# A change to a kernel

A Trainium2 kernel in raw Bass. Each change is traced through the code before it is run; then its result is given, and at the end why.

## The inputs

From the reference program:

~~~python
D_MODEL = 1024
BATCH = 1
SEQ = 512
DEPTH = 2
GRID_W = 64
CTX_LEN = 256
N_MIXERS = 4
EPS = 1e-6
ROPE_THETA = 10000.0
Q_BLOCK = 128
FNET_GROUPS = 8
FNET_GROUP_DIM = D_MODEL // FNET_GROUPS
DIFF_HEAD_DIM = 64
DIFF_HEADS = D_MODEL // (2 * DIFF_HEAD_DIM)
HGRN_EXPAND = 128
HGRN_HEADS = D_MODEL // HGRN_EXPAND
HGRN_HEAD_V = D_MODEL // HGRN_HEADS
HGRN_FORGET_DIM = HGRN_HEADS * HGRN_EXPAND
HGRN_CHUNK = 64
GQA_HEAD_DIM = 128
GQA_Q_HEADS = D_MODEL // GQA_HEAD_DIM
GQA_KV_HEADS = 2
GQA_GROUP = GQA_Q_HEADS // GQA_KV_HEADS
D_FF = -(-8 * D_MODEL // (3 * 256)) * 256
N_FNET_LAYERS = len(range(0, DEPTH, N_MIXERS))
N_DIFF_LAYERS = len(range(1, DEPTH, N_MIXERS))
N_HGRN_LAYERS = len(range(2, DEPTH, N_MIXERS))
N_GQA_LAYERS = len(range(3, DEPTH, N_MIXERS))
DEPTH_2 = 1
N_META = 16
CHUNK = 128
PAD = CHUNK - N_META
D_SSD = 2 * D_MODEL
SSD_HEAD_DIM = 64
H_SSD = D_SSD // SSD_HEAD_DIM
SSD_GROUPS = 4
D_STATE = 128
CONV_K = 4
H_ATT = 16
ATT_HEAD_DIM = 64
def setup_inputs(seed=0):
    out = dict(first_inputs(seed))
    for name, value in second_inputs(seed + 1).items():
        if name != "x":
            out[name + "_2"] = value
    return out
def setup_inputs(seed=0):
    import zlib
    import numpy as np
    out = dict(_drawn_inputs(seed))
    spreads = {}
    factors = {'fnet_b_out': 6.073, 'diff_q_gain': 8.0, 'diff_k_gain': 8.0, 'diff_subln_gain': 4.311}
    for name, (base, spread) in spreads.items():
        noise = np.random.default_rng([zlib.crc32(name.encode()), seed]).standard_normal(out[name].shape)
        drawn = base * np.exp(spread * noise) if base else spread * noise
        out[name] = __import__('jax').numpy.asarray(drawn.astype(out[name].dtype))
    for name, factor in factors.items():
        out[name] = (out[name] * factor).astype(out[name].dtype)
    return out
~~~

## The kernel

This version passes the check below. Parts that the changes do not touch are left out, as marked.

~~~python
from contextlib import ExitStack
import numpy as np
import concourse.bass as bass
from concourse import mybir
F32 = mybir.dt.float32
F32R = mybir.dt.float32r
ALU = mybir.AluOpType
ACT = mybir.ActivationFunctionType
AX = mybir.AxisListType
P = 128
D = 1024
KC = D // P
# ... lines 13 to 15 left out
F = 2816
FC = F // P
GROUPS = [(0, 8), (8, 16), (16, FC)]
# ... lines 19 to 25 left out
NR = 2
# ... lines 27 to 43 left out
    k[:, K_NEG:K_NEG + P] = np.where(i[None, :] > i[:, None], NEG, 0.0)
    a = 2 * np.pi * (np.outer(i, i) % P) / P
    k[:, K_DFT:K_DFT + P] = np.cos(a)
    k[:, K_DFT + P:K_DFT + 2 * P] = np.sin(a)
    row = np.repeat(np.arange(LAT // 64, dtype=np.float32), 64)
    col = np.tile(np.arange(64, dtype=np.float32), LAT // 64)
    nf = DH // 4
    inv = (np.float32(10000.0) ** (-np.arange(nf, dtype=np.float32) / np.float32(nf))).astype(np.float32)
    ang = np.concatenate([row[:, None] * inv, col[:, None] * inv], axis=-1).astype(np.float32).astype(np.float64).T
    k[:, K_COS:K_COS + LAT] = np.tile(np.cos(ang), (4, 1))
    k[:, K_SIN:K_SIN + LAT] = np.tile(np.concatenate([-np.sin(ang), np.sin(ang)]), (2, 1))
    def dft(n):
        j = np.arange(n)
        a = 2 * np.pi * (np.outer(j, j) % n) / n
        t = np.stack([np.cos(a), -np.sin(a)], axis=1) / np.sqrt(n * P)
        return np.ascontiguousarray(t.reshape(n // P, P, 2 * n).transpose(1, 0, 2).reshape(P, -1), np.float32)
    return k, dft(LAT), dft(CTX)
def stream_plan():
    plan = [("ada", 0, b) for b in range(8)]
    for g in range(KC):
        plan += [("ada", 0, 8 + 2 * g), ("ada", 0, 9 + 2 * g)]
    plan += [("fnet", cb) for cb in range(4)]
    for layer in range(2):
        for lo, hi in GROUPS:
            for c in range(lo, hi):
                plan += [("in", layer, c)] + ([("ada", 1, c)] if layer == 0 else [])
            for cb in range(4):
                plan += [("down", layer, lo, cb)] + ([("ada", 1, FC + cb)] if (layer, hi) == (0, FC) and cb < 2 else [])
        if layer == 0:
            plan += [(w, cb) for w in ("dk", "dq", "dv") for cb in range(4)]
            plan += [("dout", cb) for cb in range(4)]
    plan += [("z", 0, 0), ("z", 0, 1)]
    for g in range(SG):
        plan += [("bc", g), ("xs", g, 0), ("xs", g, 1)]
        plan += [("z", g + 1, j) for j in range(2) if g + 1 < SG] + [("ps", g, 0), ("ps", g, 1)]
    for f in range(4):
        plan += [("q", f), ("k", f), ("v", f), ("za", f)]
    for cb in range(4):
        plan += [("gs", cb), ("ga", cb), ("pa", cb)]
    plan += [("wo", cb) for cb in range(4)]
    return plan
def step_plan(plan):
    return [(key + (i,) if key[0] == "ps" else key) for key in plan if key[0] != "ada" for i in range(2 if key[0] == "ps" else 1)]
def kernel_body(nc, io, kt_d, dl_d, dc_d, xsave, out, dump=None, stage=99):
    PLAN = stream_plan()
    N_OF = {key: n for n, key in enumerate(PLAN)}
    STEPS = step_plan(PLAN)
    T_OF = {key: t for t, key in enumerate(STEPS)}
    SPLIT = [key for key in PLAN if key[0] != "ada"]
    S_OF = {key: n for n, key in enumerate(SPLIT)}
    w_ada, w_in2 = io["w_ada"], io["w_in_2"][0]
    def source(key):
        kind = key[0]
        if kind == "ada":
# ... lines 98 to 100 left out
        if kind == "down":
            _, layer, lo, cb = key
            return io["ffn_w_out"][layer], P * lo, dict(GROUPS)[lo] - lo, 256 * cb
# ... lines 104 to 116 left out
    with ExitStack() as ctx:
        here = [ctx]
        def sb(name, shape, dt=F32):
            return here[-1].enter_context(nc.sbuf_tensor(name, shape, dt))
        def sem(name):
            return ctx.enter_context(nc.semaphore(name))
        bank = [ctx.enter_context(nc.psum_tensor(f"bank{i}", [P, 512], F32)) for i in range(4, 8)]
        two = [ctx.enter_context(nc.psum_tensor(f"two{i}", [P, 1024], F32)) for i in range(2)]
        bank = [two[0][:, 0:512], two[0][:, 512:1024], two[1][:, 0:512], two[1][:, 512:1024]] + [b[:, :] for b in bank]
        kt = sb("kt", [P, N_K])
        ident, ones, blk = kt[:, K_ID:K_ID + P], kt[:, K_ONE:K_ONE + P], kt[:, K_BLK:K_BLK + P]
# ... lines 128 to 130 left out
        cond = sb("cond", [P, KC, 2])
        ada = [sb(f"ada{i}", [P, 48, 2]) for i in range(2)]
        mult = sb("mult", [P, 4, KC, 2])
# ... lines 134 to 136 left out
        wdtf = sb("wdtf", [P, KC, 48])
        wd = (sb("wdH", [P, KC, 48], F32R), sb("wdL", [P, KC, 48], F32R))
        bdtf = sb("bdtf", [P, 48])
        alog = sb("alog", [P, 32])
        dskip = sb("dskip", [P, 32])
        lamv = sb("lamv", [P, 4 * DH])
        lamt = sb("lamt", [P, DH])
        lams = sb("lams", [P, 8])
        ring = sb("ring", [P, NR, KC, 256])
        def apart(name, shape):
            return sb(name + "H", shape, F32R), sb(name + "L", shape, F32R)
        def phase():
            s = ExitStack()
            here.append(s)
            return s
        def leave():
            here.pop().close()
        phase()
        early = sb("early", [P, 4, KC, 256])
        leave()
# ... lines 157 to 162 stand in the diff
        phase()
        xraw = sb("xraw", [P, 6, D])
        mraw = sb("mraw", [META, D])
        rowA, rowB, rowC = sb("rowA", [N_A, P]), sb("rowB", [N_B, P]), sb("rowC", [N_C, P])
        leave()
        yT = apart("yT", [P, KC, ROWS])
        dftL = sb("dftL", [P, NT, 2, LAT])
        dftC = sb("dftC", [P, 2, 2, CTX])
        fa = sb("fa", [P, 6, 256])
        gb = sb("gb", [P, KC, 2])
        leave()
        phase()
        sq1, rstd1 = sb("sq1", [P, 2, ROWS]), sb("rstd1", [P, ROWS])
        h1 = apart("h1", [P, KC, ROWS])
        hid = apart("hid", [P, 8, ROWS])
        gateS = sb("gateS", [P, 2, ROWS])
        leave()
        phase()
        kT = sb("kT", [P, HEADS, ROWS])
        qT = sb("qT", [P, HEADS, LAT])
# ... lines 183 to 258 left out
        leave()
        leave()
        leave()
        phase()
        under = sb("under", [P, 6144])
        orow = sb("orow", [P, 4, D])
        xback = sb("xback", [P, KC, LAT])
        gpost = sb("gpost", [P, D])
        leave()
        s_load, s_tab, s_x = sem("s_load"), sem("s_tab"), sem("s_x")
        s_x2, s_dft, s_small = sem("s_x2"), sem("s_dft"), sem("s_small")
        ring_ready = [sem(f"ring_ready{i}") for i in range(NR + 4)]
        s_cols_t, s_cols = sem("s_cols_t"), sem("s_cols")
        s_cond, s_xt, s_xlat, s_xctx, s_meta_t, s_meta = sem("s_cond"), sem("s_xt"), sem("s_xlat"), sem("s_xctx"), sem("s_meta_t"), sem("s_meta")
        ada_done, ada_taken, s_mult = sem("ada_done"), sem("ada_taken"), sem("s_mult")
        n_sq, n_used, n_sum, n_ln, n_rstd, h_ready = sem("n_sq"), sem("n_used"), sem("n_sum"), sem("n_ln"), sem("n_rstd"), sem("h_ready")
        tile_done = sem("tile_done")
        f_a, f_acopy, f_y, f_ycopy = sem("f_a"), sem("f_acopy"), sem("f_y"), sem("f_ycopy")
        r_tmp, r_res = sem("r_tmp"), sem("r_res")
        g_silu, g_hid = sem("g_silu"), sem("g_hid")
# ... lines 279 to 284 stand in the diff
        e_full, e_hi, m_full, m_hi, b_yhi = (sem(x) for x in ("e_full", "e_hi", "m_full", "m_hi", "b_yhi"))
        f_ylo, a_of, a_ohi = sem("f_ylo"), sem("a_of"), sem("a_ohi")
        a_wtd = sem("a_wtd")
        k_sq, k_sum, k_rstd, k_norm, k_rot, k_done = sem("k_sq"), sem("k_sum"), sem("k_rstd"), sem("k_norm"), sem("k_rot"), sem("k_done")
        v_copy, v_copyd, s_lam, s_lamx = sem("v_copy"), sem("v_copyd"), sem("s_lam"), sem("s_lamx")
        a_s, a_max, a_exp, a_w, a_wt, a_wtc, a_pv, a_sq, a_ms, a_rs, a_o = (sem(x) for x in (
            "a_s", "a_max", "a_exp", "a_w", "a_wt", "a_wtc", "a_pv", "a_sq", "a_ms", "a_rs", "a_o"))
        (c_in, c_acc, c_out, c_t, c_tev, z_act, x_act, x_dve, m_gate, m_mix, o_act) = (sem(x) for x in (
            "c_in", "c_acc", "c_out", "c_t", "c_tev", "z_act", "x_act", "x_dve", "m_gate", "m_mix", "o_act"))
        (d_zero, d_raw, d_biased, d_u, d_w, d_ln, d_expa, d_adt, d_sums, d_dec, d_ct, d_cta) = (sem(x) for x in (
            "d_zero", "d_raw", "d_biased", "d_u", "d_w", "d_ln", "d_expa", "d_adt", "d_sums", "d_dec", "d_ct", "d_cta"))
        (p_lseg, p_xdt, p_xds, p_xd, e_seg, e_exp, e_cb, e_cbm, e_m, e_y, e_yoff, e_st, e_h, e_gated, e_ss, e_rs, e_un, e_t, e_tev) = (sem(x) for x in (
            "p_lseg", "p_xdt", "p_xds", "p_xd", "e_seg", "e_exp", "e_cb", "e_cbm", "e_m", "e_y", "e_yoff", "e_st", "e_h",
            "e_gated", "e_ss", "e_rs", "e_un", "e_t", "e_tev"))
        (b_one, b_k, b_q, b_s, b_max, b_exp, b_pt, b_pta, b_ptd, b_o, b_y, b_yt, b_ytev) = (sem(x) for x in (
            "b_one", "b_k", "b_q", "b_s", "b_max", "b_exp", "b_pt", "b_pta", "b_ptd", "b_o", "b_y", "b_yt", "b_ytev"))
        (o_ss, o_rs, o_xt, o_fin, s_out) = (sem(x) for x in ("o_ss", "o_rs", "o_xt", "o_fin", "s_out"))
        block = ctx.enter_context(nc.Block())
        class Chain:
            def __init__(self, eng, s):
                self.eng, self.s, self.n = eng, s, 0
            def __call__(self, ins):
                self.n += 1
# ... lines 308 to 316 stand in the diff
            kind = key[0]
            if kind == "fnet":
                return [(r_res, 2 * key[1] + 2)]
            if kind == "in":
                return [(g_full, FC * key[1] + key[2] + 1)]
            if kind == "down":
                _, layer, lo, cb = key
                return [(r_res, (8, 40)[layer] + 8 * [a for a, _ in GROUPS].index(lo) + 2 * cb + 2)]
            if kind == "dout":
                return [(r_res, 32 + 2 * key[1] + 2)]
            if kind in ("dk", "dq"):
                return [(k_norm, (8 if kind == "dq" else 0) + 2 * key[1] + 2)]
            if kind == "dv":
                return [(v_copy, key[1] + 1), (v_copyd, key[1] + 1)]
            if kind in ("bc", "xs"):
                return [(c_in, conv_tile(key, 1) + 1)]
            if kind == "ps":
                return [(m_ps, 4 * key[1] + 2 * key[2] + key[3] + 1)]
            if kind == "z":
                return [(z_act, 2 * key[1] + key[2] + 1)]
            if kind in ("q", "k", "v"):
                i = 3 * key[1] + "qkv".index(kind) + 1
# ... lines 339 to 354 left out
        def slot_of(n):
            return n % (NR + 4) if n < EARLY else (n - EARLY) % NR
        def slot(n):
            i = slot_of(n)
            return ring[:, i] if i < NR else early[:, i - NR]
        def before_in_slot(n):
            return max((m for m in range(n) if slot_of(m) == slot_of(n)), default=None)
        def last_tile(key):
            return 2 * T_OF[key + (1,) if key[0] == "ps" else key] + 2
        def arrived(n):
            return sum(32 if PLAN[m][0] in ("in", "bc") else 16 for m in range(n + 1) if slot_of(m) == slot_of(n))
        def split_block(n):
            key = SPLIT[n]
            kc = source(key)[2] if key[0] not in ("in", "bc", "ps") else KC
            return slot(N_OF[key])[:, 0:kc], wH[:, n % NS, 0:kc], wL[:, n % NS, 0:kc]
        @block.sync
        def _(sp):
# ... lines 372 to 374 left out
            def stream(n):
                key = PLAN[n]
                before = before_in_slot(n)
                if before is not None:
                    sp.wait_ge(*blocks_used(PLAN[before]))
                to, ready = slot(n), ring_ready[slot_of(n)]
# ... lines 381 to 404 left out
            end = {0: N_OF[("in", 0, 0)], 1: N_OF[("dk", 0)], 2: N_OF[("in", 1, 0)], 3: N_OF[("z", 0, 0)]}.get(stage, len(PLAN))
            end += {0: 3, 1: 2, 2: 3, 3: 0}.get(stage, 0)
            for n in range(8, end):
                stream(n)
                if n == N_OF[("z", 0, 1)]:
# ... lines 410 to 413 left out
            elif stage == 1:
                sp.wait_ge(r_res, 8 + 24)
            elif stage == 2:
                sp.wait_ge(r_res, 8 + 24 + 8)
            elif stage == 3:
                sp.wait_ge(r_res, 8 + 24 + 8 + 24)
            sp.wait_ge(s_small, 112)
            if stage < 4:
                sp.dma_start(dump, xT[:].rearrange("p c r -> p (c r)")).then_inc(s_dump, 16)
                sp.dma_start(out[0, 0:P, :], kt[:, 0:D]).then_inc(s_dump, 16)
                sp.wait_ge(s_dump, 32)
                return
            sp.wait_ge(x_out, 16)
            sp.wait_ge(tile_done, 2 * T_OF[("pa", 3)] + 2)
            sp.dma_start(xback[:], xsave).then_inc(x_back, 16)
            sp.wait_ge(e_tev, 16)
            sp.dma_start(gpost[:], io["norm_post_2"].broadcast_to([P, D])).then_inc(o_post, 16)
            for i in range(NT):
                sp.wait_ge(o_fin, 2 * i + 2)
                sp.dma_start(out[0, i * P:(i + 1) * P, :], orow[:, i, :]).then_inc(s_out, 16)
# ... lines 434 to 445 stand in the diff
                pe.wait_ge(ring_ready[slot_of(n)], arrived(n))
                return slot(n)
            def begin(key):
                t = step[0]
                assert STEPS[t] == key, (STEPS[t], key)
                step[0] += 1
                if t >= 2:
                    for w in banks_read(t - 2):
                        pe.wait_ge(*w)
                return t % 2
            def tile(s, half, parts, extra):
                n = len(parts)
                for i, (w, r, wait) in enumerate(parts):
                    if wait is not None:
                        pe.wait_ge(*wait)
                    m = nc.tensor.matmul(bank[3 * s + half], w, r[:, 0:LAT], start=i == 0, stop=i == n - 1)
                if extra:
                    for i, (w, r, _) in enumerate(parts):
                        m = nc.tensor.matmul(bank[3 * s + 2][:, 256 * half:256 * half + extra], w,
                                             r[:, LAT:LAT + extra], start=i == 0, stop=i == n - 1)
                m.then_inc(tile_done, 1)
            def exact(w, a, n, c, wait=None, first=0):
                parts = []
                for k in range(n):
                    on = (wait[0], wait[1] + k + 1) if wait else None
                    parts += [(w[0][:, k, c:c + P], a[0][:, k, :], on), (w[0][:, k, c:c + P], a[1][:, k, :], None),
                              (w[1][:, k, c:c + P], a[0][:, k, :], None)]
                return parts
# ... lines 474 to 485 stand in the diff
                for kc in range(KC):
                    pe.wait_ge(n_sq, NORM_SQ[i] + kc + 1)
                    for a, b, half in halves(with_ctx):
                        m = nc.tensor.matmul(bank[6 + half][:, 0:b - a], ones, sq[:, kc % 2, a:b],
                                             start=kc == 0, stop=kc == KC - 1)
                    m.then_inc(n_used, 1)
            pe.wait_ge(s_load, 16)
            pe.wait_ge(s_tab, 16 * 13)
            nc.tensor.transpose(bank[0][:, 0:N_A], rowA[:, :], kt[0:N_A, K_ID:K_ID + N_A]).then_inc(s_cols_t, 1)
            nc.tensor.transpose(bank[1][:, 0:N_B], rowB[:, :], kt[0:N_B, K_ID:K_ID + N_B]).then_inc(s_cols_t, 1)
            nc.tensor.transpose(bank[2][:, 0:N_C], rowC[:, :], kt[0:N_C, K_ID:K_ID + N_C]).then_inc(s_cols_t, 1)
            pe.wait_ge(s_cond, 2)
            pe.wait_ge(s_x, 64)
            pe.wait_ge(s_x2, 48)
            pe.wait_ge(s_cols, 3)
            for kc in range(KC):
                if kc >= 2:
                    pe.wait_ge(s_xlat, kc - 1)
                    pe.wait_ge(s_xctx, kc - 1)
                for i in range(NT):
                    nc.tensor.transpose(bank[3 * (kc % 2)][:, i * P:(i + 1) * P], xraw[:, i, kc * P:(kc + 1) * P], ident)
                for i in range(2):
                    m = nc.tensor.transpose(bank[3 * (kc % 2) + 2][:, i * P:(i + 1) * P], xraw[:, 4 + i, kc * P:(kc + 1) * P], ident)
                m.then_inc(s_xt, 1)
            for kc in range(KC):
                m = nc.tensor.transpose(bank[1][:, kc * META:(kc + 1) * META], mraw[:, kc * P:(kc + 1) * P],
                                        kt[0:META, K_ID:K_ID + META])
# ... lines 513 to 520 stand in the diff
                    pe.wait_ge(f_acopy, 3 * g)
                    pe.wait_ge(f_y, 2 * g)
                else:
                    pe.wait_ge(s_xlat, KC)
                    pe.wait_ge(s_xctx, KC)
                    pe.wait_ge(s_meta, 1)
                for rt in range(6):
                    m = nc.tensor.matmul(bank[rt // 2][:, 256 * (rt % 2):256 * (rt % 2) + 256],
                                         hT[:, g, rt * P:(rt + 1) * P], dft128, start=True, stop=True)
                    if rt % 2:
                        m.then_inc(f_a, 1)
            def dft_rows(g):
                pe.wait_ge(f_acopy, 3 * g + 3)
                if g == 0:
                    pe.wait_ge(s_dft, 32)
                if g >= 2:
                    pe.wait_ge(f_ylo, 2 * (g - 1))
                lat, cx = bank[3 + g % 2], bank[5]
                for i in range(NT):
                    for j in range(2):
                        m = nc.tensor.matmul(lat, fa[:, i, P * j:P * j + P], dftL[:, i, j, :],
                                             start=i + j == 0, stop=i + j == NT)
                m.then_inc(f_y, 1)
                if g:
                    pe.wait_ge(f_ylo, 2 * g)
                for i in range(2):
                    for j in range(2):
                        m = nc.tensor.matmul(cx[:, 0:CTX], fa[:, 4 + i, P * j:P * j + P], dftC[:, i, j, :],
                                             start=i + j == 0, stop=i + j == 2)
# ... lines 550 to 560 stand in the diff
                w = weights(("fnet", cb))
                for j in range(2):
                    tile(s, j, exact(w, yT, KC, P * j), CTX)
            if stage == 0:
                return
            def ffn(layer, first_h):
                extra = CTX if layer == 0 else 0
                for lo, hi in GROUPS:
                    for c in range(lo, hi):
                        s = begin(("in", layer, c))
# ... lines 571 to 585 stand in the diff
            ffn(0, KC)
            if stage == 1:
                return
            pe.wait_ge(ada_taken, 48)
            norm_sums(2, True)
            done = [0]
            def stat(i, with_ctx):
                pe.wait_ge(k_sq, i + 1)
                if i:
                    pe.wait_ge(k_rstd, i)
                else:
                    pe.wait_ge(n_rstd, 6)
                for a, b, half in halves(with_ctx):
                    m = nc.tensor.matmul(bank[6 + half][:, 0:b - a], blk, sq2[:, i % 2, a:b], start=True, stop=True)
                m.then_inc(k_sum, 1)
            for i, kind in enumerate(["dk"] * 8 + ["dq"] * 8):
                cb, j = (i % 8) // 2, i % 2
                if j == 0:
                    s = begin((kind, cb))
                    w = weights((kind, cb))
                tile(s, j, exact(w, h2, KC, P * j, (h_ready, 2 * KC) if i == 0 else None), CTX if kind == "dk" else 0)
# ... lines 607 to 641 left out
            def head_stat(h):
# ... lines 643 to 645 left out
                nc.tensor.matmul(bank[7], ones, sq3[:, h % 2, 0:LAT], start=True, stop=True).then_inc(a_ms, 1)
# ... lines 647 to 682 left out
            for kc in range(KC):
                pe.wait_ge(n_sq, NORM_SQ[4] + kc + 1)
                nc.tensor.matmul(bank[6], ones, sqb[:, kc % 2, 0:LAT], start=kc == 0, stop=kc == KC - 1)
                nc.tensor.matmul(bank[7][:, 0:META], ones, sqb[:, kc % 2, LAT:ALL], start=kc == 0, stop=kc == KC - 1) \
# ... lines 687 to 698 left out
            def gemm(key, a=un, pieces=((0, META, ALL, 0, LAT),)):
                s = begin(key)
                w = weights(key)
                for j in range(2):
                    for third, lo, hi, at, width in pieces:
                        o = bank[3 * s + (2 if third else j)]
                        at = width * j if third else at
                        for k in range(3 * KC):
                            kc, x, y = k // 3, *((0, 0), (0, 1), (1, 0))[k % 3]
                            m = nc.tensor.matmul(o[:, at:at + hi - lo], w[y][:, kc, P * j:P * j + P], a[x][:, kc, lo:hi],
# ... lines 709 to 747 left out
            for i in range(3):
                nc.tensor.matmul(bank[6][:, 224 + 32 * i:256 + 32 * i], ones, adt[:, i, :], start=True, stop=True)
            nc.tensor.matmul(bank[6][0:META, 320:352], lower[0:META, 0:META], adt[0:META, 4, :], start=True, stop=True).then_inc(d_sums, 1)
            for i in range(NT):
                c = slice(i * P, (i + 1) * P)
                nc.tensor.matmul(bank[7][0:16, c], logf[0:META, 4, :], ones[0:META, :], start=True, stop=False)
                for j in range(i):
                    nc.tensor.matmul(bank[7][0:16, c], logf[:, j, :], ones, start=False, stop=False)
# ... lines 756 to 916 left out
        def _(act):
            link = Chain(act, a_chain)
            def rows(dst, a, n, src):
                act.dma_start(dst[a:a + n, :], src).then_inc(s_tab, 16)
# ... lines 921 to 944 left out
            for j, r in enumerate((ROW_C, ROW_CC)):
                nc.scalar.activation(cond[:, :, j], colA[:, r:r + 8], ACT.Silu).then_inc(s_cond, 1)
# ... lines 947 to 951 left out
            def split_hi(n):
                if n >= len(SPLIT):
                    return
                at = N_OF[SPLIT[n]]
                act.wait_ge(ring_ready[slot_of(at)], arrived(at))
                if n < NS:
                    act.wait_ge(ada_done, EARLY)
                if n >= NS:
                    act.wait_ge(tile_done, last_tile(SPLIT[n - NS]))
                raw, hi, _ = split_block(n)
                nc.scalar.activation(hi, raw, ACT.Copy).then_inc(w_hi, 1)
            def modulated_hi(i):
# ... lines 964 to 969 left out
                for kc in range(KC):
                    act.wait_ge(h_full, KC * (i - 1) + kc + 1)
                    for a, b, half in halves(i < 3):
                        m = nc.scalar.activation(h[0][:, kc, a:b], tmp[:, kc % 2, a:b], ACT.Identity, bias=ada[i // 2][:, o + kc, half:half + 1])
# ... lines 974 to 1009 left out
            def ffn(layer):
                for lo, hi in GROUPS:
                    for k in range(lo, hi):
                        t = T_OF[("in", layer, k)]
                        s, c = t % 2, FC * layer + k
# ... lines 1015 to 1024 left out
                        nc.scalar.activation(hid[0][:, k - lo, 0:end], gateS[:, c % 2, 0:end], ACT.Copy).then_inc(g_hi, 1)
                        split_hi(S_OF[("in", layer, k)] + NS)
                    for cb in range(4):
                        split_hi(S_OF[("down", layer, lo, cb)] + NS)
# ... lines 1029 to 1144 left out
            def conv(key):
# ... lines 1146 to 1156 left out
                for j in range(2):
# ... lines 1158 to 1165 left out
                    elif j == 0:
# ... lines 1167 to 1310 left out
                t = T_OF[("wo", cb)]
                act.wait_ge(tile_done, 2 * t + 2)
                for i in range(2):
                    m = nc.scalar.activation(orow[:, 2 * i:2 * i + 2, 256 * cb:256 * cb + 256],
                                             bank[3 * (t % 2) + i].rearrange("p (a n) -> p a n", a=2), ACT.Copy)
                    if i == 0:
                        link(m)
                m.then_inc(o_act, 1)
                split_hi(S_OF[("wo", cb)] + NS)
            act.wait_ge(o_ss, 4)
            link(nc.scalar.activation(stt4[:, 4:8], stt4[:, 0:4], ACT.Ln, bias=epsc[:], scale=1.0 / D))
            link.wait()
            nc.scalar.activation(stt4[:, 4:8], stt4[:, 4:8], ACT.Exp, scale=-0.5).then_inc(o_rs, 1)
        @block.vector
        def _(dve):
            link = Chain(dve, v_chain)
            nc.vector.memset(epsc[:], EPS)
            for kc in range(KC):
                dve.wait_ge(s_xt, kc + 1)
                nc.vector.tensor_copy(xT[:, kc, 0:LAT], bank[3 * (kc % 2)]).then_inc(s_xlat, 1)
# ... lines 1331 to 1339 stand in the diff
                nc.vector.scalar_tensor_tensor(out=mult[:, i], in0=ada[layer][:, 24 * w + 8:24 * w + 16, :], scalar=1.0,
                                               in1=colA[:, ROW_NG + 8 * i:ROW_NG + 8 * i + 8].unsqueeze(2).broadcast_to([P, KC, 2]),
                                               op0=ALU.add, op1=ALU.mult).then_inc(s_mult, 1)
                dve.wait_ge(s_mult, i + 1)
            def modulated_full():
                dve.wait_ge(n_rstd, 2)
                for kc in range(KC):
                    link(nc.vector.tensor_tensor(hT[:, kc, :], xT[:, kc, :], rstd0[:], ALU.mult))
                    if kc:
                        scale_shift(kc - 1)
                scale_shift(KC - 1)
            def scale_shift(kc):
                link.wait()
                for a, b, half in halves(True):
                    m = nc.vector.tensor_scalar(hT[:, kc, a:b], hT[:, kc, a:b], mult[:, 0, kc, half:half + 1],
                                                ada[0][:, kc, half:half + 1], ALU.mult, ALU.add)
                m.then_inc(h_ready, 1)
            def modulated(i, with_ctx):
                layer, w = i // 2, i % 2
                h, rstd, tmp = (None, (h1, rstd1, gateS), (h2, rstd2, htmp), (h1, rstd1, gateS))[i]
                dve.wait_ge(n_rstd, {1: 4, 2: 6, 3: 7}[i])
                def low(kc):
                    dve.wait_ge(h_hi, KC * (i - 1) + kc + 1)
                    for a, b, half in halves(with_ctx):
                        m = nc.vector.scalar_tensor_tensor(out=h[1][:, kc, a:b], in0=tmp[:, kc % 2, a:b], scalar=ada[layer][:, 24 * w + kc, half:half + 1],
                                                           in1=h[0][:, kc, a:b].bitcast(F32), op0=ALU.add, op1=ALU.subtract)
                        if with_ctx and not half:
                            link(m)
                    m.then_inc(h_ready, 1)
                for kc in range(KC):
                    if kc >= 2:
                        dve.wait_ge(h_ready, KC * i + kc - 1)
                    for a, b, half in halves(with_ctx):
                        m = nc.vector.scalar_tensor_tensor(out=tmp[:, kc % 2, a:b], in0=xT[:, kc, a:b], scalar=mult[:, i, kc, half:half + 1],
                                                           in1=rstd[:, a:b], op0=ALU.mult, op1=ALU.mult)
                        if with_ctx and not half:
                            link(m)
                    m.then_inc(h_full, 1)
                    if kc:
                        low(kc - 1)
                low(KC - 1)
            def split_lo(n):
                if n >= len(SPLIT):
                    return
                dve.wait_ge(w_hi, n + 1)
# ... lines 1385 to 1409 stand in the diff
            split_lo(0)
            split_lo(1)
            for m in range(KC):
                for a, b, half in halves(True):
                    link(nc.vector.tensor_scalar(xT[:, m, a:b], xT[:, m, a:b], gb[:, m, half:half + 1], None, ALU.add))
            link.wait()
            def residual(t, layer, piece, cb, with_ctx):
                s = t % 2
                dve.wait_ge(tile_done, 2 * t + 2)
                for j in range(2):
                    m = 2 * cb + j
                    for a, b, half in halves(with_ctx):
                        src = bank[3 * s + 2][:, 256 * j:256 * j + 256] if half else bank[3 * s + j]
                        i = nc.vector.scalar_tensor_tensor(out=xT[:, m, a:b], in0=src, scalar=ada[layer][:, 8 * piece + m, half:half + 1],
                                                           in1=xT[:, m, a:b], op0=ALU.mult, op1=ALU.add)
                        if with_ctx and not half:
                            link(i)
                    i.then_inc(r_res, 1)
            for cb in range(4):
                residual(T_OF[("fnet", cb)], 0, 2, cb, True)
                split_lo(cb + NS)
            if stage == 0:
                return
            def ffn(layer):
                end = ROWS if layer == 0 else LAT
                for g, (lo, hi) in enumerate(GROUPS):
                    for k in range(lo, hi):
                        t = T_OF[("in", layer, k)]
                        s, c = t % 2, FC * layer + k
                        dve.wait_ge(tile_done, 2 * t + 2)
                        dve.wait_ge(g_silu, c + 1)
                        m = nc.vector.tensor_tensor(gateS[:, c % 2, 0:LAT], gateS[:, c % 2, 0:LAT], bank[3 * s + 1], ALU.mult)
                        if layer == 0:
                            link(m)
                            m = nc.vector.tensor_tensor(gateS[:, c % 2, LAT:ROWS], gateS[:, c % 2, LAT:ROWS],
                                                        bank[3 * s + 2][:, 256:512], ALU.mult)
                        m.then_inc(g_full, 1)
                        dve.wait_ge(g_hi, c + 1)
                        nc.vector.tensor_tensor(hid[1][:, k - lo, 0:end], gateS[:, c % 2, 0:end], hid[0][:, k - lo, 0:end].bitcast(F32), ALU.subtract) \
# ... lines 1449 to 1460 stand in the diff
                return
            dve.wait_ge(s_small, 16 * 7)
            multipliers(2)
            multipliers(3)
            modulated(2, True)
            def normed(i):
                with_ctx = i < 8
                gain = colA[:, ROW_KG:ROW_KG + 1] if i < 8 else colA[:, ROW_QG:ROW_QG + 1]
                t, j = T_OF[("dk", 0)] + i // 2, i % 2
                dst = kT if i < 8 else qT
                h = i % 8
                dve.wait_ge(k_rstd, i + 1)
                if with_ctx:
                    link(nc.vector.scalar_tensor_tensor(out=kT[:, h, LAT:ROWS], in0=bank[3 * (t % 2) + 2][:, 256 * j:256 * j + 256],
                                                        scalar=gain, in1=rstd2[:, LAT:ROWS], op0=ALU.mult, op1=ALU.mult))
                nc.vector.scalar_tensor_tensor(out=kraw[:], in0=bank[3 * (t % 2) + j], scalar=gain,
                                               in1=rstd2[:, 0:LAT], op0=ALU.mult, op1=ALU.mult).then_inc(k_norm, 1)
                dve.wait_ge(k_norm, i + 1)
                link(nc.vector.tensor_tensor(dst[:, h, 0:LAT], kraw[:], cosT, ALU.mult))
                if i:
# ... lines 1481 to 1487 left out
                nc.vector.tensor_tensor(dst[:, h, 0:LAT], dst[:, h, 0:LAT], krot[:], ALU.add).then_inc(k_done, 1)
# ... lines 1489 to 1500 left out
            for j in range(2):
                link(nc.vector.tensor_tensor_reduce(lamt[:], lamv[:, 2 * j * DH:(2 * j + 1) * DH], lamv[:, (2 * j + 1) * DH:(2 * j + 2) * DH],
                                                    1.0, 0.0, ALU.mult, ALU.add, lams[:, j:j + 1]))
# ... lines 1504 to 1508 left out
            link(nc.vector.tensor_scalar(lams[:, 6:7], lams[:, 0:1], -LAM_INIT, None, ALU.add))
            link(nc.vector.tensor_scalar(lamt[:, 0:1], colA[:, ROW_SUB:ROW_SUB + 1], 1.0 - LAM_INIT, None, ALU.mult))
            def combine(u):
# ... lines 1512 to 1518 left out
                nc.vector.scalar_tensor_tensor(out=prob[:, u % 2, 1, :], in0=prob[:, u % 2, 1, :], scalar=m[:, 1, 3:4],
                                               in1=prob[:, u % 2, 0, :], op0=ALU.mult, op1=ALU.add).then_inc(a_w, 1)
# ... lines 1521 to 1582 left out
            link(nc.vector.tensor_tensor(dtr[:, 0:4, :], bank[6][:, 0:192].rearrange("p (a n) -> p a n", a=4),
                                    bdtf[:].unsqueeze(1).broadcast_to([P, 4, 48]), ALU.add))
            link(nc.vector.tensor_tensor(dtr[0:META, 4, :], bank[6][0:META, 192:240], bdtf[0:META, :], ALU.add))
# ... lines 1586 to 1588 left out
            nc.vector.tensor_scalar(dtw, dtu, 1.0, None, ALU.add).then_inc(d_w, 1)
            dve.wait_ge(d_w, 1)
            link(nc.vector.reciprocal(dta, dtw))
            link(nc.vector.scalar_tensor_tensor(out=dtu, in0=dtw, scalar=-1.0, in1=dtu, op0=ALU.add, op1=ALU.subtract))
# ... lines 1593 to 1596 left out
            link(nc.vector.tensor_tensor(dtl, dtl, dtu, ALU.add))
            link.wait()
            link(nc.vector.scalar_tensor_tensor(out=dtv[:], in0=dtr[:, :, 0:32], scalar=0.0, in1=dtl[:, :, 0:32], op0=ALU.max, op1=ALU.add))
# ... lines 1600 to 1604 left out
            def conv(i):
# ... lines 1606 to 1613 left out
                for k in range(4):
# ... lines 1615 to 1618 left out
                    else:
                        m = nc.vector.scalar_tensor_tensor(out=cacc[:, i % 2, :], in0=x, scalar=w, in1=cacc[:, i % 2, :],
                                                           op0=ALU.mult, op1=ALU.add)
# ... lines 1622 to 1631 left out
            for g in range(SG):
# ... lines 1633 to 1662 left out
                for i in range(NT):
# ... lines 1664 to 1670 left out
                    if i < 3:
# ... lines 1672 to 1678 left out
                        nc.vector.tensor_tensor(Hst[:, (i + 1) % 2, :], Hst[:, (i + 1) % 2, :], bank[5], ALU.add).then_inc(e_h, 1)
# ... lines 1680 to 1686 left out
                    link(nc.vector.tensor_tensor(y, y, xd[:], ALU.add))
                    link.wait()
                    dve.wait_ge(e_y, n + 1)
                    link(nc.vector.tensor_tensor(y, y, bank[3], ALU.add))
# ... lines 1691 to 1703 left out
                for b in range(2):
                    for part in range(2):
                        t = T_OF[("ps", g, b, part)]
                        for j in range(2):
# ... lines 1708 to 1711 left out
                            else:
                                o = nc.vector.tensor_tensor(acc[:, m, :], acc[:, m, :], bank[3 * (t % 2) + j], ALU.add)
# ... lines 1714 to 1782 left out
            for cb in range(4):
# ... lines 1784 to 1793 left out
                nc.vector.tensor_tensor(gsb[:], gsb[:], gab[:], ALU.add).then_inc(m_full, 1)
# ... lines 1795 to 1802 left out
            for i in range(NT):
                nc.vector.tensor_tensor_reduce(junk[:, D * i:D * i + D], orow[:, i, :], orow[:, i, :], 1.0, 0.0, ALU.mult, ALU.add, stt4[:, i:i + 1]) \
# ... lines 1805 to 1807 left out
            for i in range(NT):
# ... lines 1809 to 1811 left out
                for j in range(2):
                    dve.wait_ge(o_xt, 2 * i + j + 1)
                    nc.vector.tensor_tensor(orow[:, i, 512 * j:512 * j + 512], orow[:, i, 512 * j:512 * j + 512], bank[6 + j], ALU.add) \
# ... lines 1815 to 1900 left out
~~~

## The check

Each version is built for the chip and then run in the instruction-level simulator with its race detector on. The run must end, and the outputs must be finite and agree with the reference within bounds. A version can fail by a data race, a semaphore race, a deadlock, NaN or inf, wrong values, a read of memory that it has not written, or a refusal by the build. The simulator fills memory that was never written with NaN and refuses most reads of bytes that still belong to an earlier tile.

## Change 1, to the kernel above

~~~diff
--- before.py
+++ after.py
@@ -157,6 +157,7 @@
         wH, wL = apart("w", [P, NS, KC, 256])
         phase()
         xT = sb("xT", [P, KC, ROWS])
+        adacc = sb("adacc", [P, 2, 2, 256])
         phase()
         sq0, rstd0 = sb("sq0", [P, 2, ROWS]), sb("rstd0", [P, ROWS])
         hT = sb("hT", [P, KC, ROWS])
@@ -279,6 +280,7 @@
         v_chain, a_chain = sem("v_chain"), sem("a_chain")
         s_dump = sem("s_dump")
         w_hi, w_lo = sem("w_hi"), sem("w_lo")
+        ada_acc = sem("ada_acc")
         h_full, h_hi, g_full, g_hi = sem("h_full"), sem("h_hi"), sem("g_full"), sem("g_hi")
         o_post = sem("o_post")
         d_wd, x_out, x_back, m_ps, c_tevm, e_off = (sem(x) for x in ("d_wd", "x_out", "x_back", "m_ps", "c_tevm", "e_off"))
@@ -308,9 +310,11 @@
                 ins.then_inc(self.s, 1)
             def wait(self):
                 self.eng.wait_ge(self.s, self.n)
+        SUMMED = [1, 3, 5, 7] + list(range(8, 48))
         def blocks_used(key):
             if key[0] == "ada":
-                return ada_done, 24 * key[1] + key[2] + 1
+                i = 24 * key[1] + key[2]
+                return (ada_acc, SUMMED.index(i) + 1) if i in SUMMED else (ada_done, i + 1)
             return w_lo, S_OF[key] + 1
         def banks_read(t):
             key = STEPS[t]
@@ -434,12 +438,9 @@
             sp.wait_ge(s_out, 16 * NT)
         @block.tensor
         def _(pe):
-            used = [0]
             step = [0]
             def weights(key):
-                n = used[0]
-                assert PLAN[n] == key, (PLAN[n], key)
-                used[0] += 1
+                n = N_OF[key]
                 if key[0] != "ada":
                     pe.wait_ge(w_lo, S_OF[key] + 1)
                     return wH[:, S_OF[key] % NS], wL[:, S_OF[key] % NS]
@@ -474,12 +475,25 @@
             def ada_block(layer, b):
                 w = weights(("ada", layer, b))
                 i = 24 * layer + b
+                assert i not in SUMMED
                 if i >= 2:
                     pe.wait_ge(ada_taken, i - 1)
                 for j in range(2):
                     for kc in range(KC):
                         m = nc.tensor.matmul(bank[6 + b % 2][:, 2 * j:2 * j + 2], w[:, kc, P * j:P * j + P],
                                              cond[:, kc, :], start=kc == 0, stop=kc == KC - 1)
+                m.then_inc(ada_done, 1)
+            def ada_reduce(layer, b):
+                i = 24 * layer + b
+                k = SUMMED.index(i)
+                pe.wait_ge(ada_acc, k + 1)
+                if i >= 2:
+                    pe.wait_ge(ada_taken, i - 1)
+                for j in range(2):
+                    for c in range(2):
+                        o = 4 * j + 2 * c
+                        m = nc.tensor.matmul(bank[6 + b % 2][:, o:o + 2], adacc[:, k % 2, c, P * j:P * j + P], ones[:, 0:2],
+                                             start=True, stop=True)
                 m.then_inc(ada_done, 1)
             def norm_sums(i, with_ctx):
                 sq = (sq0, sq1, sq2, sq1)[i]
@@ -513,8 +527,9 @@
             m.then_inc(s_meta_t, 1)
             norm_sums(0, True)
             pe.wait_ge(n_rstd, 2)
-            for b in range(8):
+            for b in range(0, 8, 2):
                 ada_block(0, b)
+                ada_reduce(0, b + 1)
             def dft_features(g):
                 pe.wait_ge(h_ready, g + 1)
                 if g:
@@ -550,11 +565,14 @@
                 m.then_inc(f_y, 1)
             dft_features(0)
             for g in range(KC):
-                ada_block(0, 8 + 2 * g)
-                ada_block(0, 9 + 2 * g)
+                if g:
+                    ada_reduce(0, 6 + 2 * g)
+                    ada_reduce(0, 7 + 2 * g)
                 dft_rows(g)
                 if g + 1 < KC:
                     dft_features(g + 1)
+            ada_reduce(0, 22)
+            ada_reduce(0, 23)
             pe.wait_ge(f_ylo, 2 * KC)
             for cb in range(4):
                 s = begin(("fnet", cb))
@@ -571,15 +589,15 @@
                         w = weights(("in", layer, c))
                         for half in range(2):
                             tile(s, half, exact(w, h1, KC, P * half, (h_ready, first_h) if c + half == 0 else None), extra)
-                        if layer == 0:
-                            ada_block(1, c)
+                        if layer == 0 and c:
+                            ada_reduce(1, c - 1)
                     for cb in range(4):
                         s = begin(("down", layer, lo, cb))
                         w = weights(("down", layer, lo, cb))
                         for j in range(2):
                             tile(s, j, exact(w, hid, hi - lo, P * j, (g_hid, FC * layer + lo) if cb + j == 0 else None), extra)
-                        if (layer, hi) == (0, FC) and cb < 2:
-                            ada_block(1, FC + cb)
+                        if (layer, hi) == (0, FC) and cb < 3:
+                            ada_reduce(1, FC - 1 + cb)
             pe.wait_ge(ada_taken, 24)
             norm_sums(1, True)
             pe.wait_ge(n_rstd, 4)
@@ -1331,9 +1349,28 @@
             def take_ada(layer, b):
                 dve.wait_ge(ada_done, 24 * layer + b + 1)
                 o = 48 * layer + 2 * b
-                nc.vector.tensor_tensor(ada[layer][:, 2 * b:2 * b + 2, :],
-                                        bank[6 + b % 2][:, 0:4].rearrange("p (a n) -> p a n", a=2),
+                o2 = 2 if 24 * layer + b in SUMMED else 1
+                src = bank[6 + b % 2][:, 0:4 * o2].rearrange("p (a n k) -> p a n k", a=2, k=o2)[:, :, :, 0]
+                nc.vector.tensor_tensor(ada[layer][:, 2 * b:2 * b + 2, :], src,
                                         colB[:, o:o + 2].unsqueeze(2).broadcast_to([P, 2, 2]), ALU.add).then_inc(ada_taken, 1)
+            def sum_ada(layer, b):
+                i, n = 24 * layer + b, N_OF[("ada", layer, b)]
+                k = SUMMED.index(i)
+                dve.wait_ge(ring_ready[slot_of(n)], arrived(n))
+                if k >= 2:
+                    dve.wait_ge(ada_done, SUMMED[k - 2] + 1)
+                w = slot(n)
+                for kc in range(KC):
+                    for c in range(2):
+                        o, x = adacc[:, k % 2, c, :], cond[:, kc, c:c + 1]
+                        if kc == 0:
+                            m = nc.vector.tensor_scalar(o, w[:, kc, :], x, None, ALU.mult)
+                        else:
+                            dve.wait_ge(v_chain, link.n - 1)
+                            m = nc.vector.scalar_tensor_tensor(out=o, in0=w[:, kc, :], scalar=x, in1=o, op0=ALU.mult, op1=ALU.add)
+                        if kc < KC - 1 or c == 0:
+                            link(m)
+                m.then_inc(ada_acc, 1)
             def multipliers(i):
                 layer, w = i // 2, i % 2
                 dve.wait_ge(ada_taken, 24 * layer + 12 * w + 8)
@@ -1385,25 +1422,38 @@
                 raw, hi, lo = split_block(n)
                 nc.vector.tensor_tensor(lo, raw, hi.bitcast(F32), ALU.subtract).then_inc(w_lo, 1)
             dve.wait_ge(s_cols, 3)
-            for b in range(8):
+            dve.wait_ge(s_cond, 2)
+            sum_ada(0, 1)
+            sum_ada(0, 3)
+            take_ada(0, 0)
+            take_ada(0, 1)
+            sum_ada(0, 5)
+            take_ada(0, 2)
+            take_ada(0, 3)
+            sum_ada(0, 7)
+            for b in range(4, 8):
                 take_ada(0, b)
             multipliers(0)
             dve.wait_ge(s_xctx, KC)
             modulated_full()
             for g in range(KC):
                 if g:
+                    take_ada(0, 6 + 2 * g)
+                    take_ada(0, 7 + 2 * g)
                     dve.wait_ge(f_y, 2 * g)
                 dve.wait_ge(f_a, 3 * g + 1)
                 nc.vector.tensor_copy(fa[:, 0:2, :].rearrange("p a n -> p (a n)"), bank[0]).then_inc(f_acopy, 1)
                 dve.wait_ge(f_acopy, 3 * g + 2)
                 dve.wait_ge(f_a, 3 * g + 3)
                 nc.vector.tensor_copy(fa[:, 4:6, :].rearrange("p a n -> p (a n)"), bank[2]).then_inc(f_acopy, 1)
-                take_ada(0, 8 + 2 * g)
-                take_ada(0, 9 + 2 * g)
+                sum_ada(0, 8 + 2 * g)
                 dve.wait_ge(f_ycopy, 2 * g + 1)
                 nc.vector.tensor_tensor(yT[1][:, g, 0:LAT], bank[3 + g % 2], yT[0][:, g, 0:LAT].bitcast(F32), ALU.subtract).then_inc(f_ylo, 1)
                 dve.wait_ge(f_ycopy, 2 * g + 2)
                 nc.vector.tensor_tensor(yT[1][:, g, LAT:ROWS], bank[5][:, 0:CTX], yT[0][:, g, LAT:ROWS].bitcast(F32), ALU.subtract).then_inc(f_ylo, 1)
+                sum_ada(0, 9 + 2 * g)
+            take_ada(0, 22)
+            take_ada(0, 23)
             multipliers(1)
             link(nc.vector.tensor_tensor(gb[:], ada[0][:, 16:24, :], colA[:, ROW_FB:ROW_FB + KC].unsqueeze(2).broadcast_to([P, KC, 2]), ALU.mult))
             link.wait()
@@ -1449,12 +1499,16 @@
                             .then_inc(g_hid, 1)
                         split_lo(S_OF[("in", layer, k)] + NS)
                         if layer == 0:
-                            take_ada(1, k)
+                            if k:
+                                take_ada(1, k - 1)
+                            sum_ada(1, k)
                     for cb in range(4):
                         residual(T_OF[("down", layer, lo, cb)], layer, 5, cb, layer == 0)
                         split_lo(S_OF[("down", layer, lo, cb)] + NS)
-                        if (layer, hi) == (0, FC) and cb < 2:
-                            take_ada(1, FC + cb)
+                        if (layer, hi) == (0, FC) and cb < 3:
+                            take_ada(1, FC - 1 + cb)
+                            if cb < 2:
+                                sum_ada(1, FC + cb)
             modulated(1, True)
             ffn(0)
             if stage == 1:
~~~

### Trace

1. Hunks in order.
- Allocation: `adacc [P,2,2,256]` F32, 4096 bytes per partition, placed after `xT`; nested phases move up.
- New semaphore `ada_acc`.
- `SUMMED` = 1, 3, 5, 7, 8..47. `blocks_used` for those ada keys changes from `ada_done` to `ada_acc`.
- `weights` uses `N_OF[key]` instead of a running counter.
- PE: `ada_block` is kept for blocks 0, 2, 4, 6. `ada_reduce` multiplies `adacc` by `ones[:, 0:2]` into bank 6 or 7, columns 0:8.
- PE order: reduces are delayed by one g or one c, in the fnet loop and `ffn`.
- DVE: `take_ada` reads a strided view. `sum_ada` reads `ring`/`early`, `cond` and `adacc`, and increments `v_chain` and `ada_acc`.
- DVE order: sums and takes are interleaved in the prologue, the fnet loop and the layer 0 FFN.

2. Arithmetic. Does the split give the same product? `sum_ada` leaves adacc[p,c,n] as the sum over kc of w[p,kc,n]·cond[p,kc,c]. The matmul with `adacc[:, k % 2, c, P*j:P*j+P]` as stationary operand (K=128, M=128) and ones as moving operand sums over p. Columns 4j+2c and 4j+2c+1 hold the same value. `"p (a n k)"` with k=2 and the final index 0 picks j, c. For unsummed blocks o2=1 gives the old layout. Values agree.

3. Operand legality. `take_ada` has one PSUM input and one SBUF input, and `sum_ada` has SBUF operands only. The scalar `cond[:, kc, c:c+1]` is a [P,1] fp32 operand. `cond` is written by ACT, and the added `dve.wait_ge(s_cond, 2)` covers it.

4. The chain inside `sum_ada`. With link.n = n0 on entry, (kc 0, c 0) and (0,1) make it n0+2. At (1,0) the wait is n0+1, which is the completion of (0,0). At (7,0) link.n = n0+14 and the wait n0+13 is (6,0). At (7,1) it is n0+15 and the wait n0+14 is (6,1). Each accumulate follows its own predecessor. The last one increments `ada_acc`; the Trainium skill's VectorE page says an op does not start until the pipe of the one before has emptied, so (7,0) has landed by then.

5. Reuse of `adacc` and of banks 6 and 7. For k ≥ 2, `dve.wait_ge(ada_done, SUMMED[k - 2] + 1)` covers PE's read of that half. PE's `ada_taken, i - 1` means take i-2 is complete, which had the same bank parity. Each `start=True` matmul stands alone, so clearing the bank's written-bits loses nothing.

6. Prologue, run by hand. DVE sums 1 and 3 (`ada_acc` 2). PE block 0, reduce 1: `ada_done` 2. DVE takes 0 and 1; sum 5 (k=2) needs `ada_done` 2; takes 2 and 3 need 4, with PE's block 2 needing `ada_taken` 1 and reduce 3 needing 2. Sum 7 needs 4. Takes 4..7 follow. On SP, whichever slots are shared, an early block waits only for block sums or blocks already reachable. No cycle.

7. Fnet loop. At g=0 DVE sums 8 (k=4, `ada_done` ≥ 6) and 9 (k=5, ≥ 8). At g=1 PE, after `dft_features(1)`, reduces 8 and 9 with `ada_acc` 5 and 6; DVE takes them, then sums 10 (k=6, ≥ 9) and 11 (≥ 10). At g=7 it takes 20 and 21 and sums 22 and 23; after the loop PE reduces 22 and 23 and DVE takes them. `multipliers(1)` needs `ada_taken` 20, present. ACT's `ada_done, EARLY` wait sits in a function whose first call and constant are left out. The loop itself closes on the printed lines.

8. Numbering for the FFN. PLAN: ada layer 0 is 0..23, fnet 24..27, ("in",0,0) 28, ("ada",1,0) 29, ("in",0,1) 30, ("ada",1,1) 31, ("in",0,2) 32. By then `slot_of` is `(n - EARLY) % NR` with NR = 2 (the first EARLY blocks are all ada blocks, as `ada_done, EARLY` needs), so 29 and 31 share a slot, and 28, 30, 32 share the other.
NS: `split_lo(0)`, `split_lo(1)`, then `split_lo(cb + NS)` from cb=0, with `w_lo` counted one per block in order; thus NS = 2. SPLIT drops the ada blocks: fnet are 0..3, ("in",0,0) is 4, ("in",0,1) is 5, ("in",0,2) is 6.

9. Fnet residual tail. cb=2 does `split_lo(4)`, which is n=28; cb=3 does `split_lo(5)`, which is n=30. Stream(29) waits on block 27, `w_lo` 4, done at cb=1. Stream(30) waits on 28, `w_lo` 5, done at cb=2. Both arrive.

10. DVE iteration k=0 of `ffn(0)`. Can `split_lo` finish before `sum_ada(1, 0)`? The order is `split_lo(S_OF[("in", layer, k)] + NS)`, which is split_lo(6), and only after it `sum_ada(1, k)`.
split_lo(6) begins with `dve.wait_ge(w_hi, n + 1)`, `w_hi` ≥ 7. ACT's split_hi(6) raises it after `act.wait_ge(ring_ready[slot_of(at)], arrived(at))` for at = 32.
SP runs `for n in range(8, end): stream(n)` in order, so stream(32) comes after stream(31). Stream(31) has `before` = 29 and executes `sp.wait_ge(*blocks_used(PLAN[before]))`, now `ada_acc` ≥ SUMMED.index(24)+1 = 21.
After the fnet loop `ada_acc` is 20. The 21st increment is `sum_ada(1, 0)`, which stands behind split_lo(6) on DVE.

11. The cycle is DVE on `w_hi` 7, ACT on the arrival of block 32, SP on `ada_acc` 21, and back to DVE. Does any other party release one of them? `ada_acc` is incremented only in `sum_ada`; `w_hi` only in `split_hi`; the waiting instruction is at the head of SP's stream. In the old code the same SP wait was `ada_done` 25, which PE supplied from `ada_block(1, 0)` after the tiles of c=0, without DVE passing split_lo(6). The change moved the consumer behind the wait. Timing cannot alter it.

12. Remaining places. The tail (takes 21, 22, 23 and sums 22, 23 in the last down group) pairs with PE's reduces: `ada_done` ends at 48 and `ada_taken` 48 is met if ever reached. Space: the largest printed phase is the FFN one, 113664 bytes over `xT`+`adacc` at 28672 and a base near 66 KB including `ring` and `w`. That is close to the usable 208 KiB, but N_K and several allocations are left out, so the total cannot be formed.

13. Weighing. A build refusal over space would come first but rests on unseen sizes. The three-engine cycle at the first FFN column is certain on every schedule. Forecast: the run stops with SP, ACT and DVE waiting on each other in layer 0's FFN.

Verdict before the run: it deadlocks (chance of passing: 3 in 100).

### Result

The version deadlocked.

~~~text
DeadlockException: Deadlock detected!
simulate(): machine quiescent with 10 timeline(s) still parked — deadlock:
  Core 0: DVE waits for ACT, ACT waits for SP, SP waits for DVE.
  Core 0: DVE is stuck at I-18855 (TensorTensor, kernel.py:1423): w_hi (Sem141) is 6 and must be >= 7. ACT I-15653 (Activation, kernel.py:980) would add 1, but comes 1 instruction after I-15652, where ACT is stuck; 141 more instructions would add to it.
  Core 0: ACT is stuck at I-15652 (EventSemaphore, just before kernel.py:980): ring_ready0 (Sem106) is 160 and must be >= 192. SP I-123 (DMACopy, kernel.py:395) would add 16, but comes 1 instruction after I-121, where SP is stuck; 114 more instructions would add to it.
  Core 0: SP is stuck at I-121 (DMACopy, kernel.py:399): ada_acc (Sem143) is 20 and must be >= 21. DVE I-18887 (TensorScalarPtr, kernel.py:1370) would add 1, but comes 17 instructions after I-18855, where DVE is stuck; 23 more instructions would add to it.
  Core 0: PL is stuck at I-22844 (Memset, kernel.py:1875): r_res (Sem135) is 8 and must be >= 64. DVE I-19184 (TensorScalarPtr, kernel.py:1473) would add 1, but comes 180 instructions after I-18855, where DVE is stuck; 55 more instructions would add to it.
  Core 0: PE is stuck at I-1620 (EventSemaphore, just before kernel.py:495): ada_acc (Sem143) is 20 and must be >= 21. DVE I-18887 (TensorScalarPt
~~~

## Trying a fix

Steps 10 and 11 found it: DVE lacks `w_hi` 7, ACT `ring_ready0` 192, SP `ada_acc` 21. Each `sum_ada` must precede the `split_lo` whose block is streamed behind its slot's reuse. The last group's `down` loop repeats the slip at `cb` 0 and 1.

~~~diff
--- before.py
+++ after.py
@@ -1498,16 +1498,16 @@
                         nc.vector.tensor_tensor(hid[1][:, k - lo, 0:end], gateS[:, c % 2, 0:end], hid[0][:, k - lo, 0:end].bitcast(F32), ALU.subtract) \
                             .then_inc(g_hid, 1)
-                        split_lo(S_OF[("in", layer, k)] + NS)
                         if layer == 0:
                             if k:
                                 take_ada(1, k - 1)
                             sum_ada(1, k)
+                        split_lo(S_OF[("in", layer, k)] + NS)
                     for cb in range(4):
                         residual(T_OF[("down", layer, lo, cb)], layer, 5, cb, layer == 0)
-                        split_lo(S_OF[("down", layer, lo, cb)] + NS)
                         if (layer, hi) == (0, FC) and cb < 3:
                             take_ada(1, FC - 1 + cb)
                             if cb < 2:
                                 sum_ada(1, FC + cb)
+                        split_lo(S_OF[("down", layer, lo, cb)] + NS)
             modulated(1, True)
             ffn(0)
~~~

`sum_ada(1, k)` needs only its own block and PE's reduce of `k - 2`, both reachable without the delayed `split_lo`. The take before it needs a reduce that follows tiles already waited for. Blocks 82, 84 and 85 then arrive too. All semaphore counts stay the same, and the build already fitted. The remaining risk is a hidden race where the shifted allocations meet tensors of left-out phases, which seems small. Chance of passing: 88 in 100.

The patched version passed the check.

The run confirms that the reordered version finishes with accepted values; the patched version was not run on a chip. The patch cures the cycle and keeps the summed blocks. It asks slightly more order than needed: where a `take_ada` stands beside it, the moved `split_lo` also follows that take, although only `sum_ada` had to go first. The `down` hunk was not tested alone, but the printed order supports it.

## Why change 1 failed

The rule, an in-order queue blocked by its own later increment, comes from code and message. Before the change, entry 29, ("ada",1,0), was released by `ada_done` from PE's `ada_block(1, 0)`, which did not need split_lo(6), so DVE's order did not matter to that release. A chip would hang too (not run): the Trainium skill's page on debugging hangs lists an unsatisfiable set of waits as a cause.

The trace in hindsight. The forecast was right, and steps 10 and 11 decided it. They do not mention the same order in the last group's `down` loop, where blocks 84 and 85 stand behind the reuse of the slots of 81 and 83.

Step 4 gives too weak a reason for "so (7,0) has landed by then": the VectorE page says the DRAIN is a start-to-start gap, "not a data-visibility fence", so the emptied pipe alone does not show it. That the conclusion itself is wrong is not shown. The patched version leaves those lines alone and passed, so the checker accepts them; a chip is not run.

Step 8 inferred EARLY without its value. The message's 160 and 192 for `ring_ready0` fit 24: the 192 is six blocks that add 16 each and three that add 32 each. Step 12's base "near 66 KB" was a guess over left-out sizes; that the build ran settles the space doubt.

To carry over. When a change moves the release of a streamed buffer, to another engine or to another place on the same one, check that the releasing instruction does not stand, on its own queue, behind a wait for a block that the in-order stream can load only after that release.
